# A change to a kernel

A Trainium2 kernel in raw Bass. Each change is traced through the code before it is run; then its result is given, and at the end why.

## The inputs

From the reference program:

~~~python
D_MODEL = 2048
BATCH = 1
SEQ = 256
DEPTH = 1
CHUNK = 64
EPS = 1e-6
NEG_INF = -1e30
D_MIX = D_MODEL
DIFF_WIDTH = D_MIX // 2
GMLP_WIDTH = D_MIX - DIFF_WIDTH
DIFF_HEADS = 8
DIFF_QK_DIM = DIFF_WIDTH // DIFF_HEADS // 2
DIFF_V_DIM = 2 * DIFF_QK_DIM
ROPE_DIMS = DIFF_QK_DIM // 4
ROPE_THETA = 500000.0
Q_BLOCK = 128
GMLP_GROUPS = 8
GMLP_GROUP_CH = GMLP_WIDTH // GMLP_GROUPS
GMLP_LEN = 128
Q_COLS = DIFF_HEADS * 2 * DIFF_QK_DIM
K_COLS = DIFF_HEADS * 2 * DIFF_QK_DIM
V_COLS = DIFF_HEADS * DIFF_V_DIM
U_COLS = GMLP_WIDTH
Z_COLS = GMLP_WIDTH
IN_COLS = Q_COLS + K_COLS + V_COLS + U_COLS + Z_COLS
PEER_HEADS = 8
PEER_N_KEYS = 128
PEER_N_EXPERTS = PEER_N_KEYS * PEER_N_KEYS
PEER_QUERY_DIM = 256
PEER_HALF = PEER_QUERY_DIM // 2
PEER_TOPK = 16
PEER_TOKEN_BLOCK = 128
kernel_name = "hymba_diffattn_gmlp_peer_block"
_drawn_inputs = setup_inputs
def setup_inputs(seed: int = 0) -> dict:
    key = jax.random.key(seed)
    ks = jax.random.split(key, 20)
    f32 = jnp.float32
    nrm = lambda k, shape, s: jax.random.normal(k, shape, f32) * s
    gain = lambda k, shape: 1.0 + 0.02 * jax.random.normal(k, shape, f32)
    return {
        "x": jax.random.normal(ks[0], (BATCH, SEQ, D_MODEL), f32),
        "mix_norm_g": gain(ks[1], (DEPTH, D_MODEL)),
        "w_in": nrm(ks[2], (DEPTH, D_MODEL, IN_COLS), D_MODEL ** -0.5),
        "lambda_q1": nrm(ks[3], (DEPTH, DIFF_QK_DIM), 0.1),
        "lambda_k1": nrm(ks[4], (DEPTH, DIFF_QK_DIM), 0.1),
        "lambda_q2": nrm(ks[5], (DEPTH, DIFF_QK_DIM), 0.1),
        "lambda_k2": nrm(ks[6], (DEPTH, DIFF_QK_DIM), 0.1),
        "subln_g": gain(ks[7], (DEPTH, DIFF_V_DIM)),
        "gmlp_z_norm_g": gain(ks[8], (DEPTH, GMLP_WIDTH)),
        "gmlp_w_s": nrm(ks[9], (DEPTH, GMLP_GROUPS, GMLP_LEN, GMLP_LEN), GMLP_LEN ** -0.5),
        "gmlp_b_s": gain(ks[10], (DEPTH, GMLP_GROUPS, GMLP_LEN)),
        "gmlp_out_g": gain(ks[11], (DEPTH, GMLP_WIDTH)),
        "w_out": nrm(ks[12], (DEPTH, D_MIX, D_MODEL), D_MIX ** -0.5),
        "ffn_norm_g": gain(ks[13], (DEPTH, D_MODEL)),
        "peer_w_q": nrm(ks[14], (DEPTH, D_MODEL, PEER_HEADS * PEER_QUERY_DIM), D_MODEL ** -0.5),
        "peer_sub_keys": nrm(ks[15], (DEPTH, PEER_HEADS, 2, PEER_N_KEYS, PEER_HALF), PEER_HALF ** -0.5),
        "peer_u": nrm(ks[16], (DEPTH, PEER_N_EXPERTS, D_MODEL), D_MODEL ** -0.5),
        "peer_v": nrm(ks[17], (DEPTH, PEER_N_EXPERTS, D_MODEL), 0.3),
        "final_norm_g": gain(ks[18], (D_MODEL,)),
    }
def setup_inputs(seed=0):
    import zlib
    import numpy as np
    out = dict(_drawn_inputs(seed))
    spreads = {}
    factors = {'lambda_q1': 3.294,
     'lambda_q2': 64.0,
     'subln_g': 12.623,
     'gmlp_z_norm_g': 21.557,
     'gmlp_b_s': 18.962,
     'gmlp_out_g': 10.647,
     'ffn_norm_g': 11.407,
     'final_norm_g': 8.046}
    for name, (base, spread) in spreads.items():
        noise = np.random.default_rng([zlib.crc32(name.encode()), seed]).standard_normal(out[name].shape)
        drawn = base * np.exp(spread * noise) if base else spread * noise
        out[name] = __import__('jax').numpy.asarray(drawn.astype(out[name].dtype))
    for name, factor in factors.items():
        out[name] = (out[name] * factor).astype(out[name].dtype)
    return out
~~~

## The kernel

This version passes the check below. Parts that the changes do not touch are left out, as marked.

~~~python
import math
import numpy as np
import concourse.bass as bass
from concourse import mybir
from contextlib import ExitStack
FP32 = mybir.dt.float32
FP32R = mybir.dt.float32r
U32 = mybir.dt.uint32
ALU = mybir.AluOpType
ACT = mybir.ActivationFunctionType
AX = mybir.AxisListType
P = 128
T, D = 256, 2048
TT = T // P
KT = D // P
HALF = D // 2
BANK = 512
HEADS, QK, VD = 8, 64, 128
ROT = 8
# ... lines 20 to 23 left out
PH, TOPK, NKEYS = 8, 16, 128
HC = 2 * PH
FLOOR = -3.0e38
NEG = -1e30
UNIT = 1024
N_PROJ, N_OUT, N_WQ = 5 * KT, 2 * KT, 2 * HC
OUT0 = N_PROJ
WQ0 = OUT0 + N_OUT
WQ_END = WQ0 + N_WQ
RAW_SLOTS, HI_SLOTS, LO_SLOTS = 4, 4, 2
# ... lines 34 to 45 stand in the diff
N_U, N_V = 2 * NKEYS, 2 * NKEYS
DT = HALF // P
Q_, K_, V_, Z_, U_ = range(5)
# ... lines 49 to 54 left out
PIECES = HC + 2 + PH + 2 * 7 + 1
PLAIN = set(range(HC)) | set(range(HC + 2, HC + 2 + PH))
# ... lines 57 to 90 stand in the diff
V_BANKS = (5, 6, 7, 3, 4, 2, 0, 1)
# ... lines 92 to 101 left out
def hybrid_peer_block(nc, x, w_in, w_out, wq_t, keys_t, u_t, peer_u, peer_v, ws_t, bs_t, gain_t, ffn_gain, z_gain,
                      final_gain, lambdas, rope, out):
    ctx = ExitStack()
    with ctx:
        base = (nc.sbuf_base + 63) // 64 * 64
        def at(name, off, shape, dt=FP32):
            return nc.alloc_sbuf_tensor_at(name, shape, dt, offset=base + off)
        def sem(name):
            return ctx.enter_context(nc.semaphore(name))
        KB = 1024
        store = at("store", 0, [P, NKEYS, ND])
        X = at("X", 0, [P, TT, D])
        GRP = at("GRP", 16 * KB, [P, 5, TT, HALF])
        MIX = at("MIX", 56 * KB, [P, TT, D])
        QT = at("QT", 72 * KB, [P, HEADS, T])
        KTr = at("KTr", 80 * KB, [P, HEADS, T])
        PR = at("PR", 88 * KB, [P, 2, 2, T])
        AM = at("AM", 92 * KB, [P, 2, T])
        AT = at("AT", 94 * KB, [P, 2, P])
# ... lines 121 to 126 left out
        WST = at("WST", 192 * KB, [P, GROUPS, P])
        LAMV = at("LAMV", 197 * KB, [P, 4, QK])
        ROPE = at("ROPE", 198 * KB, [P, 2, TT, ROT])
        SC = at("SC", 44 * KB, [P, TT, HC, NKEYS])
        QTQ = at("QTQ", 60 * KB, [P, HC, T])
# ... lines 132 to 140 left out
        ROWS = at("ROWS", 92 * KB, [P, 3, PH * TOPK])
        SPK = at("SPK", 94 * KB, [P, 3, PICKS], U32)
        KEYS = at("KEYS", 96 * KB, [P, HC, NKEYS])
# ... lines 144 to 150 stand in the diff
        FG = at("FG", 0, [P, D])
        FJ = at("FJ", 8 * KB, [P, HALF])
# ... lines 153 to 157 left out
        V_RAW = at("V_RAW", 128 * KB, [P, V_RING, UNIT])
# ... lines 159 to 170 stand in the diff
            t = at(name, off[0], shape, dt)
            off[0] += (n + 31) // 32 * 32
            return t
        SEL4 = at("SEL4", off[0] + 16 * ND, [P, NA])
# ... lines 175 to 181 stand in the diff
        IDENT = small("IDENT", [P, P])
        IOTA = small("IOTA", [P, NKEYS])
        GT = small("GT", [P, 3, KT])
        BS = small("BS", [P, GROUPS])
        SS = small("SS", [P, 12])
# ... lines 187 to 193 left out
        DOTS = small("DOTS", [P, 2, NG])
        PS = ctx.enter_context(nc.psum_tensor("PS", [P, 8, BANK], FP32))
# ... lines 196 to 198 left out
        spk_dram = nc.dram_tensor("spk_spill", [NS, 3, PICKS], U32).ap()
        raw_ready = [sem(f"raw_ready{i}") for i in range(RAW_SLOTS)]
        hi_ready, used = sem("hi_ready"), sem("used")
        lo_ready = [sem(f"lo_ready{i}") for i in range(LO_SLOTS)]
# ... lines 203 to 214 left out
        tr_done, tr_hi, tr_lo = sem("tr_done"), sem("tr_hi"), sem("tr_lo")
# ... lines 216 to 221 left out
        heads_ready = sem("heads_ready")
# ... lines 223 to 229 stand in the diff
        ring_ready = [sem(f"ring_ready{i}") for i in range(RING)]
        v_ready = [sem(f"v_ready{i}") for i in range(V_RING)]
        top_ready, low_dve, low_pool = sem("top_ready"), sem("low_dve"), sem("low_pool")
# ... lines 233 to 239 stand in the diff
        row_ready = [sem(f"row_ready{i}") for i in range(ROW_SLOTS)]
        halves, dots, dots_gelu, sel_ready = sem("halves"), sem("dots"), sem("dots_gelu"), sem("sel_ready")
# ... lines 242 to 316 left out
        def _(pool):
# ... lines 318 to 336 left out
            for n in range(BESIDE0 + 1, BESIDE1, 2):
                pool.wait_ge(hi_ready, n + 1)
                pool.wait_ge(used, n - (LO_SLOTS - 1))
                nc.gpsimd.tensor_tensor(LO[:, n % 2, :], RAW[:, n % 4, :], HI[:, n % 4, :].bitcast(FP32),
                                        ALU.subtract).then_inc(lo_ready[n % 2], 1)
            pool.wait_ge(x1_ready, 8)
            for tt in range(TT):
                pool.dma_start(x1_dram[tt * P:(tt + 1) * P, :], X[:, tt, :]).then_inc(x1_saved, 16)
# ... lines 345 to 354 stand in the diff
            pool.wait_ge(fgain_ready, 16 * 2)
            pool.wait_ge(xs_back, 16)
            for half in range(2):
                cols = slice(half * HALF, (half + 1) * HALF)
# ... lines 359 to 369 stand in the diff
                pool.wait_ge(top_ready, n + 1)
# ... lines 371 to 383 stand in the diff
                    pool.wait_ge(low_dve, LOW_COUNT[2 * j + 4])
                    low(2 * j + 5)
                if j == ROWS_SAVED_AT:
                    pool.wait_ge(spk, 1)
# ... lines 388 to 407 stand in the diff
            late += [(FG[:, c * BANK:(c + 1) * BANK], final_gain[:, c * BANK:(c + 1) * BANK].broadcast_to([P, BANK]), fg_ready)
                     for c in range(D // BANK)]
            for k in range(len(HALF_STEPS) + ROW_SLOTS, HALVES):
# ... lines 411 to 421 left out
        def _(act):
            def hi_part(slot):
                nc.scalar.activation(HI[:, slot, :], RAW[:, slot, :], ACT.Copy).then_inc(hi_ready, 1)
            def hi(n):
                act.wait_ge(raw_ready[n % 4], 16 * (n // RAW_SLOTS + 1))
# ... lines 427 to 436 stand in the diff
                    act.wait_ge(sums, n_sums[0])
# ... lines 438 to 442 left out
            def transposed_hi(kp, bank, count, gain):
                act.wait_ge(tr_done, count)
                for k in (2 * kp, 2 * kp + 1):
                    src = PS[:, bank, (k % 2) * T:(k % 2 + 1) * T]
                    ins = nc.scalar.activation(xT[:, k, 0, :], src, ACT.Copy, scale=GT[:, gain, k:k + 1])
# ... lines 448 to 557 left out
            nc.scalar.activation(XS[:, 1, HALF:D], X[:, 1, HALF:D], ACT.Copy, scale=SS[:, 9:10]).then_inc(xs_last, 1)
            for kp in range(KT // 2):
# ... lines 560 to 568 stand in the diff
                    act.wait_ge(used, WQ_END - HI_SLOTS + n + 1)
                else:
                    act.wait_ge(top_used, n - HI_SLOTS + 1)
                    act.wait_ge(low_pool if by_pool(n - HI_SLOTS) else low_dve, LOW_COUNT[n - HI_SLOTS])
                nc.scalar.activation(HI[:, n % HI_SLOTS, :], raw_of(n), ACT.Copy).then_inc(top_ready, 1)
            def gelu(j):
                act.wait_ge(summed, j + 1)
                if j < SPREAD0:
                    nc.scalar.activation(store[:, j, :], store[:, j, :], ACT.Gelu_apprx_tanh).then_inc(gelus, 1)
                    return
                t = gated(j)
# ... lines 580 to 590 stand in the diff
                act.wait_ge(picks_tr, o + 1)
                rows = S0 if tt else P
                nc.scalar.activation(EG[:, :, tt * P:tt * P + rows],
                                     PS[:, 7 - o, 0:3 * P].rearrange("p (a b) -> p a b", b=P)[:, :, 0:rows], ACT.Copy)                    .then_inc(picks_out, 1)
# ... lines 595 to 602 left out
            def put_gates(b):
                if b == 0:
                    act.wait_ge(spk_saved, 16)
                act.wait_ge(g_mul, b + 1)
                j0, t0 = SPREAD0 + b, b * TOKB
# ... lines 608 to 613 stand in the diff
                    act.wait_ge(low_used, N_U + 2 * (q - W_PAIRS) + 2)
                if 2 * q < NKEYS:
                    act.wait_ge(g_mul, N_BATCH)
                    act.wait_ge(g_done, N_BATCH)
                    if j + 1 >= SPREAD0:
                        act.wait_ge(landed, j + 1 - SPREAD0 + 1)
                if q == 1:
                    act.wait_ge(low_used, N_U - 1)
# ... lines 622 to 627 stand in the diff
                low_half_out(j)
# ... lines 629 to 633 left out
                if j != NKEYS - 2:
# ... lines 635 to 656 stand in the diff
                nc.scalar.activation(OUTB[:, i, ND:T], PS[:, V_BANKS[i], 2 * ND:2 * ND + NS], ACT.Copy)
                nc.scalar.activation(OUTA[:, i, ND:T], PS[:, V_BANKS[i], 2 * ND + NS:2 * ND + 2 * NS], ACT.Copy)\
# ... lines 659 to 678 left out
        def _(dve):
            chain = [0]
            v = nc.vector
            def link(ins):
                chain[0] += 1
                ins.then_inc(dve_chain, 1)
                dve.wait_ge(dve_chain, chain[0])
            def split(u):
                v.tensor_tensor(LO[:, u % 2, :], RAW[:, u % 4, :], HI[:, u % 4, :].bitcast(FP32),
                                ALU.subtract).then_inc(lo_ready[u % 2], 1)
            def lo(n):
                if BESIDE0 <= n < BESIDE1 and n % 2:
                    return
                dve.wait_ge(hi_ready, n + 1)
# ... lines 693 to 702 stand in the diff
                dve.wait_ge(tr_hi, count)
                for k in (2 * kp, 2 * kp + 1):
                    src = PS[:, bank, (k % 2) * T:(k % 2 + 1) * T]
                    hi_part = xT[:, k, 0, :].bitcast(FP32)
                    ins = v.scalar_tensor_tensor(xT[:, k, 1, :], src, GT[:, gain, k:k + 1], hi_part,
# ... lines 708 to 870 left out
            lo(WQ0)
            lo(WQ0 + 1)
            for kp in range(KT // 2):
# ... lines 874 to 894 stand in the diff
                v.max_index(places[:, 0:8], values[:, 0:8], row)
                link(v.match_replace(row, values[:, 0:8], row, FLOOR))
                link(v.max(values[:, 8:16], row))
                link(v.max_index(places[:, 8:16], values[:, 8:16], row))
# ... lines 899 to 908 stand in the diff
                heads = [slice(0, PH // 2), slice(PH // 2, PH)]
                for hs in heads:
                    link(v.tensor_tensor(CAND[:, hs], s1[:, hs].unsqueeze(3).broadcast_to(grid),
# ... lines 912 to 947 left out
            def piece():
                o = 0 if done[0] < PIECES else 1
# ... lines 950 to 955 stand in the diff
# ... lines 956 to 965 left out
            def sum_halves(j):
# ... lines 967 to 971 left out
                v.tensor_tensor(dst.rearrange("p (q c) -> p q c", q=TMP_ROWS),
                                PS[:, j % S_BANKS, 0:ND].rearrange("p (q c) -> p q c", q=TMP_ROWS), TMPL, ALU.add).then_inc(summed, 1)
            def one_hots(b):
# ... lines 975 to 987 stand in the diff
                dve.wait_ge(gelus, j0)
                part = store[:, 0:j0, t0:t0 + TOKB]
                v.tensor_tensor(part, part, PS[:, G_BANK + b % 2, 0:TOKB * NKEYS]
                                .rearrange("p (t j) -> p j t", t=TOKB)[:, 0:j0, :], ALU.mult).then_inc(g_mul, 1)
            def land(j):
                dve.wait_ge(gelus, j + 1)
                dve.wait_ge(g_put, min(N_BATCH, j + 1 - SPREAD0))
# ... lines 995 to 1021 stand in the diff
# ... lines 1022 to 1026 left out
            for j in range(NKEYS):
# ... lines 1028 to 1040 left out
                if 0 <= b + 1 < N_BATCH:
                    assert done == [PIECES, PIECES]
# ... lines 1043 to 1050 stand in the diff
                dve.wait_ge(half_done, DT * half + i + 1)
                v.tensor_reduce(dst[:, i, 0:ND], PS[:, V_BANKS[i], 0:2 * ND].rearrange("p (a t) -> p t a", a=2), AX.X, ALU.add)\
                    .then_inc(flushed, 1)
            for u in range(N_V):
                if u % 2 == 0:
# ... lines 1056 to 1059 left out
                            flush(0, i, OUTA)
# ... lines 1061 to 1078 stand in the diff
            def add_out(c, tt, count):
                dve.wait_ge(out_tr, count)
                cols = slice(c * BANK, (c + 1) * BANK)
# ... lines 1082 to 1107 left out
        def _(pe):
# ... lines 1109 to 1135 left out
            def column_unit(u, bank, low_ready, ready=None):
                def tile(kk):
                    return (KT // 2) * (u % 2) + kk, slice(kk * P, (kk + 1) * P)
                def high_part(kk):
                    k, cols = tile(kk)
                    if ready:
                        ready(k)
                    return mm(PS[:, bank, :], HI[:, u % 4, cols], xT[:, k].rearrange("p a t -> p (a t)"),
                              start=k == 0, stop=k == KT - 1)
                for kk in range(7):
                    high_part(kk)
                low_ready()
                for kk in range(8):
                    k, cols = tile(kk)
                    if ready:
                        ready(k)
                    mm(PS[:, bank, 0:T], LO[:, u % 2, cols], xT[:, k, 0, :], start=False, stop=False)
                high_part(7).then_inc(used, 1)
            def x_part(k, part):
                return lambda tt: xT[:, k, part, tt * P:(tt + 1) * P]
            def high_ready(n):
                pe.wait_ge(hi_ready, n + 1)
            def low_ready(n):
                return lambda: pe.wait_ge(lo_ready[n % 2], n // 2 + 1)
# ... lines 1160 to 1272 left out
            for tt in range(TT):
                for k, n in ((KT - 2, WQ0 - 2), (KT - 1, WQ0 - 1)):
                    for c in range(2):
# ... lines 1276 to 1278 left out
                        ins = mm(dst, x_part(k, 1)(tt), HI[:, n % 4, cols], start=False, stop=k == KT - 1)
# ... lines 1280 to 1284 left out
            for tt, half in ((0, 0), (0, 1), (1, 0), (1, 1)):
                if tt and half:
                    pe.wait_ge(xs_last, 1)
# ... lines 1288 to 1310 stand in the diff
                pe.wait_ge(picks, o + 1)
# ... lines 1312 to 1325 stand in the diff
                    last.then_inc(sc_done, 1)
            def low_wait(n):
                pe.wait_ge(low_pool if by_pool(n) else low_dve, LOW_COUNT[n])
            def score_high(n, kk):
                j, half = divmod(n, 2)
# ... lines 1331 to 1333 left out
            def score_low(n, kk):
                j, half = divmod(n, 2)
# ... lines 1336 to 1338 left out
            for n in range(N_U):
# ... lines 1340 to 1346 left out
                for kk in range(DT):
                    ins = score_high(n, kk)
                ins.then_inc(top_used, 1)
                if n:
                    low_wait(n - 1)
# ... lines 1352 to 1359 stand in the diff
                if n % 2 and 0 <= j - 1 - SPREAD0 < N_BATCH:
                    spread(j - 1 - SPREAD0)
            low_wait(N_U - 1)
            for kk in range(DT):
                ins = score_low(N_U - 1, kk)
            ins.then_inc(low_used, 1)
            def value_high(v, i):
                return mm(PS[:, V_BANKS[i], 0:2 * ND].rearrange("p (a t) -> p a t", a=2),
                          HI[:, v % HI_SLOTS, i * P:(i + 1) * P], weights_of(v),
                          start=v % NKEYS == 0, stop=False)
# ... lines 1370 to 1380 stand in the diff
            pe.wait_ge(g_put, N_BATCH)
            def last_unit(v, half):
                low_wait(N_U + v - 1)
                low_wait(N_U + v)
                for i in range(DT):
                    ins = value_high(v, i)
                    if i == DT - 1:
                        ins.then_inc(top_used, 1)
                    ins = value_low(v - 1, i)
                    if i == DT - 1:
                        ins.then_inc(low_used, 1)
                    ins = value_low(v, i)
# ... lines 1393 to 1399 stand in the diff
            for v in range(N_V):
                half, j = divmod(v, NKEYS)
# ... lines 1402 to 1407 left out
                for i in range(DT):
# ... lines 1409 to 1412 left out
                    ins = value_high(v, i)
                ins.then_inc(top_used, 1)
                if j:
                    low_wait(N_U + v - 1)
                    for i in range(DT):
                        ins = value_low(v - 1, i)
# ... lines 1419 to 1427 stand in the diff
                for i in range(4):
                    last = nc.tensor.transpose(PS[:, V_BANKS[g], i * P:(i + 1) * P], src[:, i0 + i, tt * P:(tt + 1) * P],
# ... lines 1430 to 1465 left out
~~~

## The check

Each version is built for the chip and then run in the instruction-level simulator with its race detector on. The run must end, and the outputs must be finite and agree with the reference within bounds. A version can fail by a data race, a semaphore race, a deadlock, NaN or inf, wrong values, a read of memory that it has not written, or a refusal by the build. The simulator fills memory that was never written with NaN and refuses most reads of bytes that still belong to an earlier tile.

## Change 1, to the kernel above

~~~diff
--- before.py
+++ after.py
@@ -34,12 +34,14 @@
 RING = 6
 V_RING = 10
 V_PLACE = [8, 9, 4, 5, 6, 7, 0, 1, 2, 3]
-NA, NB_ = 32, 16
+NA, NB_ = 32, 24
 NS = NA + NB_
 ND = T - NS
-GROUPS_A, GROUPS_B = P * NA // P, P * NB_ // P
+PICKS = PH * TOPK
+ROWS_A, ROWS_B = P // NA, P // NB_
+PB = ROWS_B * NB_
+GROUPS_A, GROUPS_B = PICKS // ROWS_A, -(-PICKS // ROWS_B)
 NG = GROUPS_A + GROUPS_B
-PICKS = PH * TOPK
 ROW_SLOTS = 3
 TMP_ROWS = 8
 S0 = ND - P
@@ -57,34 +59,42 @@
 ROOTS_AT = (24, 27)
 BANK0 = (0, 4, 0, 4, 4)
 TILE_ORDER = (1, 0)
-CHOICE0 = 2
-GATES_AT = (20, 48)
-PICKS_AT = (31, 58)
-ROWS_SAVED_AT, ROWS_BACK_AT = 32, 35
+EARLY = 12
+CHOICE0 = 1
+def piece_steps():
+    steps, j = [-1] * EARLY, CHOICE0
+    while len(steps) < 2 * PIECES:
+        steps += [j] * min(2 - j % 2, 2 * PIECES - len(steps))
+        j += 1
+    return steps
+PIECE_STEPS = piece_steps()
+PIECE_COUNT = {j: PIECE_STEPS.count(j) for j in range(NKEYS)}
+PLAIN_STEP = {j: PIECE_COUNT[j] > 0 and all(k % PIECES in PLAIN for k in range(2 * PIECES) if PIECE_STEPS[k] == j)
+              for j in range(NKEYS)}
+BEST_PIECE = HC + 2 + PH
+GATES_AT = tuple(PIECE_STEPS[o * PIECES + BEST_PIECE] + 1 for o in range(TT))
+PICKS_AT = tuple(PIECE_STEPS[o * PIECES + PIECES - 1] + 2 for o in range(TT))
+ROWS_SAVED_AT, ROWS_BACK_AT = PICKS_AT[0] + 1, PICKS_AT[0] + 4
 TOKB = 4
 N_BATCH = ND // TOKB
-SPREAD0 = 60
+SPREAD0 = PICKS_AT[1] + 2
 SPREAD_END = SPREAD0 + N_BATCH
 FIRST_WEIGHTS_AT = SPREAD_END + 2
-def piece_counts():
-    counts, plain, k = {}, {}, 0
-    for j in range(CHOICE0, NKEYS):
-        n = min(2 - j % 2, 2 * PIECES - k)
-        counts[j] = n
-        plain[j] = n > 0 and all((k + i) % PIECES in PLAIN for i in range(n))
-        k += n
-    assert k == 2 * PIECES
-    return counts, plain
-PIECE_COUNT, PLAIN_STEP = piece_counts()
 HALVES = 4 * NG
-HALF_STEPS = list(range(40, SPREAD0, 3)) + list(range(SPREAD0, SPREAD_END, 2)) + list(range(SPREAD_END, NKEYS - 7))
+ROOM = [j for j in range(ROWS_BACK_AT + 3, SPREAD0) if PIECE_COUNT[j] == 0 or PLAIN_STEP[j]]
+HALF_STEPS = sorted(ROOM + [j for j in range(SPREAD0, SPREAD_END) if j % 4] + list(range(SPREAD_END, NKEYS - 7))
+                    + list(range(SPREAD_END, NKEYS - 7, 4)))
 FREE_UNITS = [u for u in range(9, 250) if u not in (NKEYS - 2, NKEYS - 1)]
 HALF_UNITS = [FREE_UNITS[i * len(FREE_UNITS) // (HALVES - len(HALF_STEPS))] for i in range(HALVES - len(HALF_STEPS))]
-LAST_DOT = HALF_UNITS[2 * NG - 1 - len(HALF_STEPS)]
-FIRST_B_DOT = HALF_UNITS[2 * GROUPS_A - len(HALF_STEPS)]
-FIRST_B_SUM = HALF_UNITS[2 * NG + 2 * GROUPS_A - len(HALF_STEPS)]
+A_DOTS, A_SUMS = 2 * GROUPS_A, 4 * GROUPS_A
+B_DOTS, B_SUMS = A_SUMS + 2 * GROUPS_B, A_SUMS + 4 * GROUPS_B
+A_GELU_AT = HALF_STEPS[A_DOTS - 1]
+B_GELU_AT = HALF_UNITS[B_DOTS - 1 - len(HALF_STEPS)]
+def half_of(k):
+    if k < A_SUMS:
+        return k < A_DOTS, k % A_DOTS // 2, k % 2
+    return k < B_DOTS, GROUPS_A + (k - A_SUMS) % (2 * GROUPS_B) // 2, k % 2
 SEL_A_AT = 2 * NKEYS - 4
-assert 0 < FIRST_B_DOT and LAST_DOT < NKEYS - 1 and FIRST_B_SUM >= NKEYS + 62
 GATHERED = {j: (ROW_SLOTS if j >= ROWS_BACK_AT else 0) + sum(i < j for i in HALF_STEPS) for j in range(NKEYS)}
 S_BANKS = 3
 G_BANK = 3
@@ -144,7 +154,6 @@
         XT0 = 112 * KB
         xT = at("xT", XT0, [P, KT, 2, T], FP32R)
         HOLES = at("HOLES", XT0, [P, 2 * KT, T])[:, :, ND:T]
-        ONE2 = HOLES[:, 16:32, 0:32]
         TMPL = HOLES[:, 16 - TMP_ROWS:16, 0:ND // TMP_ROWS]
         OUTA = at("OUTA", XT0 + 8 * KB, [P, DT, T])
         X1R = at("X1R", 20 * KB, [P, TT, D])
@@ -159,12 +168,12 @@
         V_LO = at("V_LO", 128 * KB, [P, V_RING, UNIT], FP32R)
         HI = at("HI", 168 * KB, [P, HI_SLOTS, UNIT], FP32R)
         X4 = at("X4", 184 * KB, [P, D])
-        X8 = at("X8", XT0 + 8 * KB, [P, D])
+        X8 = at("X8", 104 * KB, [P, D])
         ACC4 = at("ACC4", 184 * KB, [P, D])
-        ACC8 = at("ACC8", 40 * KB, [P, D])
+        ACC8 = at("ACC8", 104 * KB, [P, D])
         FGAIN = at("FGAIN", 192 * KB, [P, D])
-        PICKED = [at("PICKED0", 192 * KB, [P, HALF]), at("PICKED1", 196 * KB, [P, HALF]), at("PICKED2", 104 * KB, [P, HALF])]
-        PK4 = at("PK4", 108 * KB, [P, 3, NG], U32)
+        PICKED = [at("PICKED0", 192 * KB, [P, HALF]), at("PICKED1", 196 * KB, [P, HALF]), at("PICKED2", 100 * KB, [P, HALF])]
+        ONE = at("ONE", 108 * KB, [P, 2, TOKB, NKEYS])
         off = [200 * KB]
         def small(name, shape, dt=FP32):
             n = 4 * int(np.prod(shape[1:]))
@@ -175,7 +184,8 @@
         SEL8 = at("SEL8", off[0] + 16 * ND + 4 * NA, [P, NB_])
         W0 = at("W0", off[0], [P, 2, 2, ND], FP32R)
         EG = small("EG", [P, 3, ND])
-        ONE1 = small("ONE1", [P, TOKB, NKEYS])
+        off[0] = 200 * KB + 16 * ND + 4 * NS
+        PK4 = small("PK4", [P, 3, NG], U32)
         W1 = at("W1", XT0, [P, 2, 2, ND], FP32R)
         W2 = at("W2", XT0 + 16 * ND, [P, 2, 2, ND], FP32R)
         WHL = [W0, W1, W2]
@@ -223,7 +233,8 @@
         at_done, at_out, pv_done, pv_out = sem("at_done"), sem("at_out"), sem("pv_done"), sem("pv_out")
         x1_ready, x1_saved, x1_back = sem("x1_ready"), sem("x1_saved"), sem("x1_back")
         tile_out = sem("tile_out")
-        keys_ready = sem("keys_ready")
+        keys_ready = [sem(f"keys_ready{i}") for i in range(4)]
+        cleared = sem("cleared")
         sc_done, sc_out = sem("sc_done"), sem("sc_out")
         best_ready, gexp = sem("best_ready"), sem("gexp")
         picks, picks_tr, picks_out = sem("picks"), sem("picks_tr"), sem("picks_out")
@@ -233,7 +244,7 @@
         top_used, low_used = sem("top_used"), sem("low_used")
         summed, gelus, landed = sem("summed"), sem("gelus"), sem("landed")
         copied = sem("copied")
-        ones, g_done, g_mul, g_put = sem("ones"), sem("g_done"), sem("g_mul"), sem("g_put")
+        compared, ones, g_done, g_mul, g_put = sem("compared"), sem("ones"), sem("g_done"), sem("g_mul"), sem("g_put")
         xs_saved, fgain_ready, xs_back = sem("xs_saved"), sem("fgain_ready"), sem("xs_back")
         x4_scaled, xg_saved, x4_ready, x8_ready = sem("x4_scaled"), sem("xg_saved"), sem("x4_ready"), sem("x8_ready")
         spk, spk_saved, spk_back = sem("spk"), sem("spk_saved"), sem("spk_back")
@@ -345,10 +356,19 @@
             pool.wait_ge(rows_ready, 5)
             pool.wait_ge(xs_last, 1)
             pool.dma_start(xs_dram, XS[S0:P, TT - 1, :]).then_inc(xs_saved, 16)
+            nc.gpsimd.memset(DOTS[:], 0.0).then_inc(cleared, 1)
+            pool.wait_ge(cleared, 1)
+            nc.gpsimd.memset(PK4[96:P, :, NG - 2:NG], 0).then_inc(cleared, 1)
+            def keys(q):
+                pool.dma_start(KEYS[:, 4 * q:4 * q + 4, :], keys_t[:, 4 * q:4 * q + 4, :]).then_inc(keys_ready[q], 16)
+            pool.wait_ge(used, WQ0 + 1)
+            keys(0)
             pool.wait_ge(used, WQ0 + 2)
             for half in range(2):
                 cols = slice(half * HALF, (half + 1) * HALF)
                 pool.dma_start(FGAIN[:, cols], ffn_gain[:, cols].broadcast_to([P, HALF])).then_inc(fgain_ready, 16)
+            pool.wait_ge(used, WQ0 + 5)
+            keys(1)
             pool.wait_ge(xs_saved, 16)
             pool.wait_ge(used, WQ0 + 6)
             pool.dma_start(X4[0:NS, :], xs_dram).then_inc(xs_back, 16)
@@ -359,11 +379,11 @@
                 nc.gpsimd.tensor_tensor(X4[0:NS, cols], X4[0:NS, cols], FGAIN[0:NS, cols], ALU.mult).then_inc(x4_scaled, 1)
             pool.wait_ge(x4_scaled, 2)
             pool.dma_start(xg_dram, X4[0:NS, :]).then_inc(xg_saved, 16)
-            for q in range(4):
-                pool.wait_ge(used, WQ0 + 14 + 2 * q)
-                pool.dma_start(KEYS[:, 4 * q:4 * q + 4, :], keys_t[:, 4 * q:4 * q + 4, :]).then_inc(keys_ready, 16)
+            for q in (2, 3):
+                pool.wait_ge(used, WQ0 + 8 * q - 3)
+                keys(q)
             pool.wait_ge(xg_saved, 16)
-            for r in range(P // NA):
+            for r in range(ROWS_A):
                 pool.wait_ge(used, WQ0 + 22 + 2 * r)
                 pool.dma_start(X4[r * NA:(r + 1) * NA, :], xg_dram[0:NA, :]).then_inc(x4_ready, 16)
             def low(n):
@@ -371,13 +391,14 @@
                 nc.gpsimd.tensor_tensor(low_of(n), raw_of(n), HI[:, n % HI_SLOTS, :].bitcast(FP32), ALU.subtract)\
                     .then_inc(low_pool, 1)
             def gather(k):
-                table = peer_u if k < 2 * NG else peer_v
-                g, half = k % (2 * NG) // 2, k % 2
+                dot, g, half = half_of(k)
+                table = peer_u if dot else peer_v
                 if k >= ROW_SLOTS:
                     pool.wait_ge(halves, k - ROW_SLOTS + 1)
-                pool.indirect_dma_start(PICKED[k % ROW_SLOTS][:], None,
+                rows = P if g < GROUPS_A else PB
+                pool.indirect_dma_start(PICKED[k % ROW_SLOTS][0:rows, :], None,
                                         table.rearrange("e (a c) -> (e a) c", a=2),
-                                        bass.IndirectOffsetOnAxis(PK4[:, half, g:g + 1], 0))\
+                                        bass.IndirectOffsetOnAxis(PK4[0:rows, half, g:g + 1], 0))\
                     .then_inc(row_ready[k % ROW_SLOTS], 16)
             for j in range(NKEYS):
                 if by_pool(2 * j + 5):
@@ -388,20 +409,22 @@
                     pool.dma_start(spk_dram, SPK[S0:P, :, :]).then_inc(spk_saved, 16)
                 if j == ROWS_BACK_AT:
                     pool.wait_ge(spk_saved, 16)
-                    for r in range(P // NA):
+                    for r in range(ROWS_A):
                         pool.dma_start(PK4[r * NA:(r + 1) * NA, :, 0:GROUPS_A],
                                        spk_dram[0:NA, :, r * GROUPS_A:(r + 1) * GROUPS_A]).then_inc(spk_back, 16)
-                    for r in range(P // NB_):
-                        pool.dma_start(PK4[r * NB_:(r + 1) * NB_, :, GROUPS_A:NG],
-                                       spk_dram[NA:NS, :, r * GROUPS_B:(r + 1) * GROUPS_B]).then_inc(spk_back, 16)
-                    pool.wait_ge(spk_back, 16 * (P // NA + P // NB_))
+                    pool.wait_ge(cleared, 2)
+                    for r in range(ROWS_B):
+                        first, n = r * GROUPS_B, min(GROUPS_B, PICKS - r * GROUPS_B)
+                        pool.dma_start(PK4[r * NB_:(r + 1) * NB_, :, GROUPS_A:GROUPS_A + n],
+                                       spk_dram[NA:NS, :, first:first + n]).then_inc(spk_back, 16)
+                    pool.wait_ge(spk_back, 16 * (ROWS_A + ROWS_B))
                 for k in range(GATHERED.get(j - 1, 0), GATHERED.get(j, 0)):
                     gather(k)
             for k in range(GATHERED[NKEYS - 1], len(HALF_STEPS) + ROW_SLOTS):
                 gather(k)
             pool.wait_ge(low_used, N_U)
             pool.wait_ge(summed, NKEYS)
-            for r in range(P // NB_):
+            for r in range(ROWS_B):
                 pool.dma_start(X8[r * NB_:(r + 1) * NB_, :], xg_dram[NA:NS, :]).then_inc(x8_ready, 16)
             late = [(X1R[:, tt, c * BANK:(c + 1) * BANK], x1_dram[tt * P:(tt + 1) * P, c * BANK:(c + 1) * BANK], x1_back)
                     for tt in range(TT) for c in range(D // BANK)]
@@ -427,10 +450,6 @@
                 if n >= HI_SLOTS:
                     act.wait_ge(used, n - (HI_SLOTS - 1))
                 hi_part(n % 4)
-            def hi_at(it, per, u):
-                act.wait_ge(raw_ready[u % 4], it * (4 * per) + 16 * (u // 4 + 1))
-                act.wait_ge(used, it * per + (u - (HI_SLOTS - 1)))
-                hi_part(u % 4)
             n_sums = [0]
             def squares(src, col, junk):
                 if n_sums[0]:
@@ -560,9 +579,15 @@
                 transposed_hi(kp, kp, 16 + kp + 1, 1)
             hi(WQ0 + 2)
             hi(WQ0 + 3)
-            with act.Fori(0, N_WQ // 4 - 1) as i:
-                for r in range(4):
-                    hi_at(i, 4, WQ0 + 4 + r)
+            def pair_scores_out(q):
+                act.wait_ge(sc_done, q + 1)
+                nc.scalar.activation(SC[:, TILE_ORDER[0], 2 * q:2 * q + 2, :],
+                                     PS[:, 4 + q // 2, q % 2 * 2 * NKEYS:(q % 2 + 1) * 2 * NKEYS]
+                                     .rearrange("p (a b) -> p a b", b=NKEYS), ACT.Copy).then_inc(sc_out, 1)
+            for m in range(4, N_WQ):
+                hi(WQ0 + m)
+                if m >= 9 and m % 4 == 1:
+                    pair_scores_out((m - 9) // 4)
             def top(n):
                 act.wait_ge(landing(n), 16 * landings(n))
                 if n < HI_SLOTS:
@@ -580,11 +605,10 @@
                 if t < ND:
                     nc.scalar.activation(store[:, j, t:ND], TMP[:, t:ND], ACT.Gelu_apprx_tanh)
                 nc.scalar.activation(TMP[:, 0:t], TMP[:, 0:t], ACT.Gelu_apprx_tanh).then_inc(gelus, 1)
-            def first_scores_out(o):
-                tt = TILE_ORDER[o]
+            def tile_scores_out():
                 for b in range(4):
-                    act.wait_ge(sc_done, 4 * o + b + 1)
-                    nc.scalar.activation(SC[:, tt, 4 * b:4 * b + 4, :],
+                    act.wait_ge(sc_done, HC // 2 + b + 1)
+                    nc.scalar.activation(SC[:, TILE_ORDER[1], 4 * b:4 * b + 4, :],
                                          PS[:, 4 + b, :].rearrange("p (a b) -> p a b", b=NKEYS), ACT.Copy).then_inc(sc_out, 1)
             def picks_to_rows(o):
                 tt = TILE_ORDER[o]
@@ -608,6 +632,12 @@
                 nc.scalar.activation(store[:, j0:NKEYS, t0:t0 + TOKB],
                                      PS[:, G_BANK + b % 2, 0:TOKB * NKEYS].rearrange("p (t j) -> p j t", t=TOKB)[:, j0:NKEYS, :],
                                      ACT.Copy).then_inc(g_put, 1)
+            def gates_into(b):
+                act.wait_ge(compared, b + 1)
+                for i in range(TOKB):
+                    t = b * TOKB + i
+                    ins = nc.scalar.activation(ONE[:, 1, i, :], ONE[:, 1, i, :], ACT.Copy, scale=EG[:, 2, t:t + 1])
+                ins.then_inc(ones, 1)
             def weights_hi(q):
                 j = 2 * q % NKEYS
                 if q >= W_PAIRS:
@@ -622,6 +652,7 @@
                 nc.scalar.activation(WHL[q % W_PAIRS][:, :, 0, :], store[:, j:j + 2, :], ACT.Copy).then_inc(w_hi, 1)
             for n in range(4):
                 top(n)
+            pair_scores_out(6)
             for j in range(NKEYS):
                 if j == 0:
                     top(4)
@@ -635,22 +666,31 @@
                     top(2 * j + 6)
                 if 0 <= j - SPREAD0 < N_BATCH:
                     put_gates(j - SPREAD0)
-                if j in (2, 4):
-                    first_scores_out(j // 2 - 1)
+                if 0 <= j + 1 - SPREAD0 < N_BATCH:
+                    gates_into(j + 1 - SPREAD0)
+                if j == 0:
+                    pair_scores_out(7)
+                if j == 2:
+                    tile_scores_out()
                 if j in GATES_AT:
                     gates_exp(GATES_AT.index(j))
                 if j in PICKS_AT:
                     picks_to_rows(PICKS_AT.index(j))
                 if j == FIRST_WEIGHTS_AT:
                     weights_hi(0)
+                if j == A_GELU_AT:
+                    act.wait_ge(dots, 1)
+                    nc.scalar.activation(DOTS[:, 0, 0:GROUPS_A], DOTS[:, 0, 0:GROUPS_A], ACT.Gelu_apprx_tanh)\
+                        .then_inc(dots_gelu, 1)
             for v in range(N_V):
                 if v % 2 == 0 and v + 4 < N_V:
                     weights_hi(v // 2 + 2)
                 if v + 5 < N_V:
                     top(N_U + v + 5)
-                if v == LAST_DOT:
-                    act.wait_ge(dots, 1)
-                    nc.scalar.activation(DOTS[:, 0, :], DOTS[:, 0, :], ACT.Gelu_apprx_tanh).then_inc(dots_gelu, 1)
+                if v == B_GELU_AT:
+                    act.wait_ge(dots, 2)
+                    nc.scalar.activation(DOTS[:, 0, GROUPS_A:NG], DOTS[:, 0, GROUPS_A:NG], ACT.Gelu_apprx_tanh)\
+                        .then_inc(dots_gelu, 1)
             nc.scalar.activation(GM[:, 2, 0:1], GM[:, 1, 0:1], ACT.Sqrt).then_inc(warm, 1)
             for i in range(DT):
                 act.wait_ge(flushed, DT + i + 1)
@@ -693,10 +733,6 @@
                 if n >= LO_SLOTS:
                     dve.wait_ge(used, n - (LO_SLOTS - 1))
                 split(n)
-            def lo_at(it, per, u):
-                dve.wait_ge(hi_ready, it * per + (u + 1))
-                dve.wait_ge(used, it * per + (u - (LO_SLOTS - 1)))
-                split(u)
             def mean(dst, src, n):
                 v.tensor_scalar(dst, src, 1.0 / n, EPS, ALU.mult, ALU.add).then_inc(means, 1)
             def transposed_lo(kp, bank, count, gain):
@@ -874,21 +910,6 @@
                 transposed_lo(kp, kp, 16 + kp + 1, 1)
             def add_halves(dst, bank):
                 v.tensor_reduce(dst, PS[:, bank, :].rearrange("p (a t) -> p t a", a=2), AX.X, ALU.add).then_inc(tile_out, 1)
-            def query_pair(i):
-                for r in range(4):
-                    lo_at(i, 4, WQ0 + 2 + r)
-                    if r % 2:
-                        dve.wait_ge(used, i * 4 + (WQ0 + r + 1))
-                        add_halves(QTQ[:, bass.ds(i * 2 + r // 2, 1), :].rearrange("p a t -> p (a t)"), r // 2)
-            with dve.Fori(0, N_WQ // 4 - 1) as i:
-                query_pair(i)
-            for r in range(4):
-                m = WQ_END - 4 + r
-                if r < 2:
-                    lo(m + 2)
-                if r % 2:
-                    dve.wait_ge(used, m + 1)
-                    add_halves(QTQ[:, HC - 2 + r // 2, :], r // 2)
             grid = [P, PH // 2, TOPK, TOPK]
             def top16(row, values, places):
                 link(v.max(values[:, 0:8], row))
@@ -899,10 +920,10 @@
             def choice(o):
                 tt = TILE_ORDER[o]
                 for c in range(HC):
-                    dve.wait_ge(sc_out, 4 * o + c // 4 + 1)
+                    dve.wait_ge(sc_out, HC // 2 + c // 4 + 1 if o else c // 2 + 1)
                     top16(SC[:, tt, c, :], S16[:, tt, c, :], I16[:, tt, c, :])
                     yield
-                dve.wait_ge(sc_out, 4 * TT)
+                dve.wait_ge(sc_out, HC // 2 + 4)
                 link(v.tensor_copy(I16F[:, tt], I16[:, tt]))
                 s1, s2 = S16[:, tt, 0:HC:2, :], S16[:, tt, 1:HC:2, :]
                 lists = I16F[:, tt, 0:HC:2, :], I16F[:, tt, 1:HC:2, :]
@@ -950,6 +971,16 @@
                 if done[o] < PIECES:
                     next(pieces[o])
                     done[o] += 1
+            dve.wait_ge(xs_saved, 16)
+            for m in range(2, N_WQ + 2):
+                if m < N_WQ:
+                    lo(WQ0 + m)
+                c = (m - 3) // 2
+                if m % 2 and c >= 0:
+                    dve.wait_ge(used, WQ0 + 2 * c + 2)
+                    add_halves(QTQ[:, c, :], c % 2)
+                if m % 2 == 0 and 0 <= (m - 8) // 2 < EARLY:
+                    piece()
             def low_pair(v):
                 if v >= N_V:
                     return
@@ -975,13 +1006,10 @@
                 if b == 0:
                     dve.wait_ge(picks_out, TT)
                 dve.wait_ge(g_done, b)
-                v.tensor_tensor(ONE1[:], IOTA[:].unsqueeze(1).broadcast_to([P, TOKB, NKEYS]),
-                                EG[:, 0, b * TOKB:(b + 1) * TOKB].unsqueeze(2).broadcast_to([P, TOKB, NKEYS]), ALU.is_equal)
-                for i in range(TOKB):
-                    t = b * TOKB + i
-                    ins = v.tensor_scalar(ONE2[:, 4 * i:4 * i + 4, :], IOTA[:].rearrange("p (q c) -> p q c", q=4),
-                                          EG[:, 1, t:t + 1], EG[:, 2, t:t + 1], ALU.is_equal, ALU.mult)
-                ins.then_inc(ones, 1)
+                t0 = b * TOKB
+                v.tensor_tensor(ONE[:], IOTA[:].unsqueeze(1).unsqueeze(1).broadcast_to([P, 2, TOKB, NKEYS]),
+                                EG[:, 0:2, t0:t0 + TOKB].unsqueeze(3).broadcast_to([P, 2, TOKB, NKEYS]), ALU.is_equal)\
+                    .then_inc(compared, 1)
             def apply_gates(b):
                 dve.wait_ge(g_done, b + 1)
                 j0, t0 = SPREAD0 + b, b * TOKB
@@ -995,27 +1023,37 @@
                 t = gated(j)
                 v.tensor_tensor(store[:, j, 0:t], store[:, j, 0:t], TMP[:, 0:t], ALU.mult).then_inc(landed, 1)
             def half_rows(k):
-                half = k % 2
-                g = k % (2 * NG) // 2
+                dot, g, half = half_of(k)
                 cols = slice(half * HALF, (half + 1) * HALF)
-                rows = PICKED[k % ROW_SLOTS][:]
+                np_ = P if g < GROUPS_A else PB
+                rows = PICKED[k % ROW_SLOTS][0:np_, :]
                 dve.wait_ge(row_ready[k % ROW_SLOTS], 16 * (k // ROW_SLOTS + 1))
-                if k < 2 * NG:
+                gates = PK4[:, 2, :].bitcast(FP32)
+                if k in (A_DOTS, B_DOTS):
+                    cols_g = slice(0, GROUPS_A) if k == A_DOTS else slice(GROUPS_A, NG)
+                    dve.wait_ge(dots_gelu, 1 if k == A_DOTS else 2)
+                    link(v.tensor_tensor(DOTS[:, 0, cols_g], DOTS[:, 0, cols_g], gates[:, cols_g], ALU.mult))
+                if dot:
                     if k == 0:
-                        dve.wait_ge(x4_ready, 16 * (P // NA))
-                    if k == 2 * GROUPS_A:
-                        dve.wait_ge(x8_ready, 16 * (P // NB_))
+                        dve.wait_ge(cleared, 2)
+                        dve.wait_ge(x4_ready, 16 * ROWS_A)
+                    if k == A_SUMS:
+                        dve.wait_ge(x8_ready, 16 * ROWS_B)
                     x_rows = X4 if g < GROUPS_A else X8
-                    ins = v.tensor_tensor_reduce(rows, rows, x_rows[:, cols], 1.0, 0.0, ALU.mult, ALU.add,
-                                                 DOTS[:, half, g:g + 1])
+                    ins = v.tensor_tensor_reduce(rows, rows, x_rows[0:np_, cols], 1.0, 0.0, ALU.mult, ALU.add,
+                                                 DOTS[0:np_, half, g:g + 1])
                 else:
-                    acc = (ACC4 if g < GROUPS_A else ACC8)[:, cols]
+                    acc = (ACC4 if g < GROUPS_A else ACC8)[0:np_, cols]
                     if g in (0, GROUPS_A):
-                        ins = v.tensor_scalar(acc, rows, DOTS[:, 0, g:g + 1], None, ALU.mult)
+                        ins = v.tensor_scalar(acc, rows, DOTS[0:np_, 0, g:g + 1], None, ALU.mult)
                     else:
                         dve.wait_ge(halves, k - 1)
-                        ins = v.scalar_tensor_tensor(acc, rows, DOTS[:, 0, g:g + 1], acc, ALU.mult, ALU.add)
+                        ins = v.scalar_tensor_tensor(acc, rows, DOTS[0:np_, 0, g:g + 1], acc, ALU.mult, ALU.add)
                 ins.then_inc(halves, 1)
+                if k in (A_DOTS - 1, B_DOTS - 1):
+                    cols_g = slice(0, GROUPS_A) if k == A_DOTS - 1 else slice(GROUPS_A, NG)
+                    dve.wait_ge(halves, k + 1)
+                    v.tensor_tensor(DOTS[:, 0, cols_g], DOTS[:, 0, cols_g], DOTS[:, 1, cols_g], ALU.add).then_inc(dots, 1)
             def weights_lo(q):
                 dve.wait_ge(w_hi, q + 1)
                 j, pair = 2 * q % NKEYS, WHL[q % W_PAIRS]
@@ -1043,8 +1081,9 @@
                     one_hots(b + 1)
                 if b >= 0:
                     land(j)
-                if j in HALF_STEPS:
-                    half_rows(HALF_STEPS.index(j))
+                for k in range(len(HALF_STEPS)):
+                    if HALF_STEPS[k] == j:
+                        half_rows(k)
                 if j == FIRST_WEIGHTS_AT:
                     weights_lo(0)
             def flush(half, i, dst):
@@ -1061,18 +1100,12 @@
                     low_pair(u + 4)
                 if u == 0:
                     dve.wait_ge(ones, N_BATCH)
-                    for sel, n in ((SEL4, NA), (SEL8, NB_)):
-                        v.tensor_reduce(sel[:], IDENT[:].rearrange("p (s t) -> p t s", t=n), AX.X, ALU.add)\
+                    for sel, n, rows in ((SEL4, NA, P), (SEL8, NB_, PB)):
+                        v.tensor_reduce(sel[:], IDENT[:, 0:rows].rearrange("p (s t) -> p t s", t=n), AX.X, ALU.add)\
                             .then_inc(sel_ready, 1)
                 if u in HALF_UNITS:
                     k = len(HALF_STEPS) + HALF_UNITS.index(u)
-                    if k == 2 * NG:
-                        dve.wait_ge(dots_gelu, 1)
-                        link(v.tensor_tensor(DOTS[:, 0, :], DOTS[:, 0, :], PK4[:, 2, :].bitcast(FP32), ALU.mult))
                     half_rows(k)
-                    if k == 2 * NG - 1:
-                        dve.wait_ge(halves, 2 * NG)
-                        v.tensor_tensor(DOTS[:, 0, :], DOTS[:, 0, :], DOTS[:, 1, :], ALU.add).then_inc(dots, 1)
             for i in range(DT):
                 flush(1, i, OUTB)
             dve.wait_ge(x1_back, 16 * TT * D // BANK)
@@ -1288,23 +1321,28 @@
                 else:
                     pe.wait_ge(rows_ready, 2 + 2 * tt + half + 1)
                 transpose_tiles(XS, range(8 * half, 8 * half + 8), 4 * half, tt)
-            def query_pair(i, first=False):
-                for r in range(4):
-                    pe.wait_ge(hi_ready, i * 4 + (WQ0 + r + 1))
-                    if r % 2 == 0 and not first:
-                        pe.wait_ge(tile_out, i * 2 + (r // 2 - 1))
-                    column_unit(r, r // 2, lambda: pe.wait_ge(lo_ready[r % 2], i * 2 + ((WQ0 + r) // 2 + 1)),
-                                (lambda k: pe.wait_ge(tr_lo, 16 + max(2, k // 2 + 1))) if first and r < 2 else None)
-            query_pair(0, first=True)
-            with pe.Fori(1, N_WQ // 4) as i:
-                query_pair(i)
+            def pair_scores(q):
+                pe.wait_ge(tile_out, 2 * q + 2)
+                pe.wait_ge(keys_ready[q // 2], 16)
+                for c in (2 * q, 2 * q + 1):
+                    last = mm(PS[:, 4 + c // 4, (c % 4) * NKEYS:(c % 4 + 1) * NKEYS],
+                              QTQ[:, c, TILE_ORDER[0] * P:(TILE_ORDER[0] + 1) * P], KEYS[:, c, :], start=True, stop=True)
+                last.then_inc(sc_done, 1)
+            for m in range(N_WQ):
+                n = WQ0 + m
+                high_ready(n)
+                if m >= 4 and m % 2 == 0:
+                    pe.wait_ge(tile_out, m // 2 - 1)
+                column_unit(n, m // 2 % 2, low_ready(n),
+                            (lambda k: pe.wait_ge(tr_lo, 16 + max(2, k // 2 + 1))) if m < 2 else None)
+                if m >= 5 and m % 4 == 1:
+                    pair_scores((m - 5) // 4)
             def spread(b):
                 pe.wait_ge(ones, b + 1)
                 if b > 1:
                     pe.wait_ge(g_put, b - 1)
                 for t in range(TOKB):
-                    last = mm(PS[:, G_BANK + b % 2, t * NKEYS:(t + 1) * NKEYS].rearrange("p (q c) -> p q c", q=4),
-                              ONE1[:, t, :], ONE2[:, 4 * t:4 * t + 4, :],
+                    last = mm(PS[:, G_BANK + b % 2, t * NKEYS:(t + 1) * NKEYS], ONE[:, 0, t, :], ONE[:, 1, t, :],
                               start=True, stop=True)
                 last.then_inc(g_done, 1)
             def picks_transposed(o):
@@ -1312,14 +1350,10 @@
                 for r in range(3):
                     last = nc.tensor.transpose(PS[:, 7 - o, r * P:(r + 1) * P], ROWS[:, r, :], IDENT[:])
                 last.then_inc(picks_tr, 1)
-            def key_scores(o):
-                tt = TILE_ORDER[o]
-                if not o:
-                    pe.wait_ge(tile_out, HC)
-                    pe.wait_ge(keys_ready, 16 * 4)
+            def tile_scores():
+                tt = TILE_ORDER[1]
                 for b in range(4):
-                    if o:
-                        pe.wait_ge(sc_out, b + 1)
+                    pe.wait_ge(sc_out, 2 * b + 2)
                     for c in range(4 * b, 4 * b + 4):
                         last = mm(PS[:, 4 + b, (c % 4) * NKEYS:(c % 4 + 1) * NKEYS], QTQ[:, c, tt * P:(tt + 1) * P],
                                   KEYS[:, c, :], start=True, stop=True)
@@ -1352,8 +1386,10 @@
                     for kk in range(DT):
                         ins = score_low(n - 1, kk)
                     ins.then_inc(low_used, 1)
-                if n in (3, 7):
-                    key_scores(n // 4)
+                if n == 1:
+                    pair_scores(7)
+                if n == 3:
+                    tile_scores()
                 for o in range(TT):
                     if n == 2 * PICKS_AT[o] + 1:
                         picks_transposed(o)
@@ -1370,11 +1406,11 @@
             def value_low(v, i):
                 return mm(PS[:, V_BANKS[i], 0:ND], low_of(N_U + v)[:, i * P:(i + 1) * P],
                           weights_of(v)[:, 0, :], start=False, stop=v % NKEYS == NKEYS - 1)
-            def gathered_out(i, acc, sel, at0, n, last):
+            def gathered_out(i, acc, sel, rows, at0, n, last):
                 for h in range(2):
                     d = (1 - h) * DT + i
                     c = 2 * ND + h * NS + at0
-                    ins = mm(PS[:, V_BANKS[i], c:c + n], acc[:, d * P:(d + 1) * P], sel[:], start=last, stop=last)
+                    ins = mm(PS[:, V_BANKS[i], c:c + n], acc[0:rows, d * P:(d + 1) * P], sel[0:rows, :], start=last, stop=last)
                 return ins
             pe.wait_ge(picks_out, TT)
             pe.wait_ge(g_mul, N_BATCH)
@@ -1393,7 +1429,7 @@
                     if half:
                         if i == 0:
                             pe.wait_ge(halves, HALVES)
-                        ins = gathered_out(i, ACC8, SEL8, NA, NB_, True)
+                        ins = gathered_out(i, ACC8, SEL8, PB, NA, NB_, True)
                     ins.then_inc(half_done, 1)
                 pe.wait_ge(half_done, DT * (half + 1))
                 pe.sem_inc(low_used, 1)
@@ -1419,9 +1455,9 @@
                     ins.then_inc(low_used, 1)
                 if v == SEL_A_AT:
                     pe.wait_ge(sel_ready, 2)
-                    pe.wait_ge(halves, HALVES - 2 * GROUPS_B)
+                    pe.wait_ge(halves, A_SUMS)
                     for i in range(DT):
-                        gathered_out(i, ACC4, SEL4, 0, NA, False)
+                        gathered_out(i, ACC4, SEL4, P, 0, NA, False)
             for g, (c, tt) in enumerate(OUT_ORDER):
                 src, i0 = (OUTA, 4 * c) if c < 2 else (OUTB, 4 * c - DT)
                 pe.wait_ge(rows_out, max(g + 1, i0 + 4))
~~~

### Trace

1. Hunks in order.
- Constants: NB_ 16→24, ROWS_A/ROWS_B/PB, GROUPS_B; piece timetable, HALF_STEPS, `half_of`, two gelu points.
- Buffers: ONE2 removed; X8 and ACC8 to 104 KB; PICKED2 to 100 KB; ONE at 108 KB; PK4 into the small area, replacing ONE1.
- Semaphores: `keys_ready` ×4, `cleared`, `compared`.
- Pool: memsets of DOTS and part of PK4, earlier keys, 120-row gathers, five B blocks.
- ACT: unrolled query loop, `pair_scores_out`, `gates_into`, two gelus.
- DVE: unrolled queries with 12 early pieces, one compare for ONE, new `half_rows`, SEL8 over 120 columns.
- PE: `pair_scores` (banks 4–7), `tile_scores`, spread from ONE, `gathered_out` with a row count.

2. Constants. NS=56, ND=200, S0=72, ROWS_A=4, ROWS_B=5, PB=120, GROUPS_A=32, GROUPS_B=26, NG=58, HALVES=232, N_BATCH=50. PIECES=41. Seventy pieces follow the 12 early ones: j=1 takes one, pairs of steps take three, ending at j=47. GATES_AT=(11,39), PICKS_AT=(22,49), SPREAD0=51, SPREAD_END=101. PSUM columns end at 2·200+2·56=512, which fits. TMPL is 25 wide inside a 56-wide hole.

3. Half schedule. ROOM is 29,30,33..37,48,49,50: 10 steps. Spread gives 37, the tail 20+5, so len(HALF_STEPS)=72. A_DOTS=64, A_SUMS=128, B_DOTS=180, B_SUMS=232. A_GELU_AT=HALF_STEPS[63]=113; B_GELU_AT is HALF_UNITS[107]=170. `half_of(64)` gives a sum with g=0, `half_of(128)` a B dot with g=32, `half_of(180)` a B sum with g=32. All fit.

4. Can the gelus deadlock? ACT at j=113 waits `dots` 1, raised by DVE at j=113 after half 63; DVE first waits `dots_gelu` 1 at k=64, j=114. At v=170 ACT issues `top(N_U + v + 5)` before waiting `dots` 2, raised in DVE u=170. No cycle on the printed lines.

5. Query loop. DVE at m=8 issues `lo(WQ0+8)` then piece 0, which waits `sc_out` 1. ACT gives it after hi(WQ0+9), needing `used` WQ0+6; PE gives `sc_done` 1 after unit 5, needing `tile_out` 2 from DVE m=5 and keys 0. Piece 4 at m=16 needs `sc_out` 3, given at ACT m=17 after hi(WQ0+17), needing `used` WQ0+14. Piece 11 at m=30 needs 6, given at ACT m=29. No cycle. `keys(3)` waits `used` WQ0+21, before PE needs it at m=29.

6. PSUM bank sharing: q and q+1 share a bank for even q. Can PE write q=1 while ACT reads q=0 in bank 4? PE waits `tile_out` 4, raised by DVE at m=9, after piece 0 waited `sc_out` 1. Ordered. q=3 and q=5 close likewise through pieces 4 and 8 at m=16 and 24.

7. Bank 7, q=6 against q=7. ACT reads with `pair_scores_out(6)` after `top(3)`. PE writes with `pair_scores(7)` at n=1, waiting only `tile_out` 16 and keys 3. DVE has no piece at m=32, so `tile_out` 16 implies only `sc_out` 6. n=1 needs only the first tops and low 0, which come before the ACT read. No printed wait orders them. The columns are disjoint (0–255, 256–511), but the Trainium skill's PSUM page guards by bank and quadrant. Lines 1340–1346 are left out and might hold a wait. By time PE has three groups of eight matmuls before the write while ACT has one conversion and a copy, so this is possible rather than certain.

8. `tile_scores` waits `sc_out` 2b+2, so each bank 4+b is read before rewriting. ACT serves `pair_scores_out(7)` at j=0; the tops around it need at most `top_used` 3, before PE's n=3 work. Closed.

9. ONE: [P,2,4,128] fp32 is 4 KB at 108–112 KB. DVE writes after `g_done` b, ACT scales after `compared` b+1, PE waits `ones` b+1. EG is ready through `picks_out` 2. At j=51 ACT needs `compared` 2; DVE compares batch 1 after spread 0. `spread` waits `g_put` b-1 for its bank. Closed.

10. X8 at 104–112 KB overlaps ONE; its DMA waits `low_used` N_U, after the last spread on PE. ACC8 replaces X8 at k=180, after `dots_gelu` 2, after every B dot. PICKED2 overlaps KEYS only at 100–104 KB, whose last reads come before j=26. Whether early keys collide with XS cannot be told: its address is left out.

11. PK4: 200 KB+3200+224=200 KB+3424, 696 bytes, beyond W0, SEL4 and SEL8. Writers: A DMAs write columns 0–31 on all 128 rows. B blocks write rows 0–23, 24–47, 48–71, 72–95 at columns 32–57 and rows 96–119 at 32–55 (first=104, n=24). The memset covers rows 96–127 at columns 56–57. A gathers take all 128 rows and B gathers take rows 0–119 only, so all indices are written.

12. Which reader takes rows 120–127? At k=180: `link(v.tensor_tensor(DOTS[:, 0, cols_g], DOTS[:, 0, cols_g], gates[:, cols_g], ALU.mult))` with cols_g=32..57 and `gates = PK4[:, 2, :].bitcast(FP32)`. It spans all 128 partitions. Rows 120–127, columns 32–55 of PK4 plane 2 have no writer under that name. ONE1, formerly at most of these bytes, is gone.

13. Does the DOTS memset rescue it? It makes DOTS rows 120–127 zero for the add and gelu, but the gate operand is still read, and 0·NaN is NaN. Later uses take `DOTS[0:np_, ...]` with np_=120, so the result would not reach an output; the read itself remains. Only a left-out early tensor over 200 KB+3424 could have put finite bytes there.

14. SEL8 sums IDENT[:,0:120] as 5×24, giving p%24==t; the matmul uses 120 rows of ACC8, all written. `gathered_out` A waits `halves` 128, B waits 232. Closed.

15. Ranking: the bank 7 pair is earlier but loosely timed and depends on hidden waits. The multiply at k=180 reads 24 gate words on each of eight partitions on every schedule, with no printed writer. The forecast is a read of never-written memory, tempered by aliases that cannot be seen.

Verdict before the run: it reads memory that it has not written, or goes out of bounds (chance of passing: 44 in 100).

### Result

The version failed with a data race.

~~~text
PsumBankConflict: PSUM bank conflict (core 0): PE WRITE(PS) and the earlier Activation READ(PS) both use PSUM bank 7, partitions 0-31, and nothing orders them: the earlier instruction is Activation instruction #317 and engine PE is only synchronized with Activation instructions through #314.
Prior Instruction I-3439 : ACT Activation wait:S[sc_done]>=7 out=[dt.float32@SC_67_set+3584:[[4096, 128], [1, 256]]] in=[dt.float32@PS_set+3584:[[4096, 128], [1, 256]], 0, 1, 0] func=ActivationFunctionType.Copy  update:S[sc_out]++1
Current Instruction I-13704 :  PE Matmult wait:S[keys_ready3]>=16 out=[dt.float32@PS_set+3840:[[4096, 128], [1, 128]]] in=[dt.float32@KEYS_80_set+1792:[[2048, 128], [1, 128]], dt.float32@QTQ_68_set+3712:[[4096, 128], [1, 128]]] start_tensor_calc=True stop_tensor_calc=True tile_size=(128, 128) tile_position=(0, 0) 
~~~

## Trying a fix

Step 7 found it: Activation #317, waiting `sc_done` 7, is `pair_scores_out(6)`; the PE write at +3840 is `pair_scores(7)`. The latter must wait `sc_out` 7; pieces cover earlier pairs. Steps 12–13's separate unwritten gate rows are cut to `np_`.

~~~diff
--- before.py
+++ after.py
@@ -1033,5 +1033,5 @@
                     cols_g = slice(0, GROUPS_A) if k == A_DOTS else slice(GROUPS_A, NG)
                     dve.wait_ge(dots_gelu, 1 if k == A_DOTS else 2)
-                    link(v.tensor_tensor(DOTS[:, 0, cols_g], DOTS[:, 0, cols_g], gates[:, cols_g], ALU.mult))
+                    link(v.tensor_tensor(DOTS[0:np_, 0, cols_g], DOTS[0:np_, 0, cols_g], gates[0:np_, cols_g], ALU.mult))
                 if dot:
                     if k == 0:
@@ -1388,4 +1388,5 @@
                     ins.then_inc(low_used, 1)
                 if n == 1:
+                    pe.wait_ge(sc_out, 7)
                     pair_scores(7)
                 if n == 3:
~~~

The seventh `sc_out` completes the bank 7 read before PE writes there. ACT reaches it after `top(3)`, which needs only query units already finished and landings, so no printed cycle arises. The eighth increment needs `sc_done` 8, raised after the wait, so the count is safe. The gate product now covers 128 rows for A and 120 for B, all written. Left-out aliases of early KEYS, ONE and X8, and other later hazards, remain the risk. Chance of passing: 62 in 100.

The patched version passed the check.

The run confirms that the patched version, not run on a chip, is free of the bank conflict in the simulator. The wait is a cure: `pair_scores(7)` can no longer start beside the copy of pair 6, and the rest of the change stays. The `np_` hunk is sound on the printed lines, but no run tested it alone, so its need is not proven.

## Why change 1 failed

The deciding rule is from the Trainium skill's PSUM page and the message: two engines on one bank and quadrant must be ordered, even at disjoint columns. Before the change, ACT read a bank only after PE had written all four of its score groups, and the second tile's `key_scores` waited `sc_out` b+1 before rewriting that bank. On a chip an overlap raises `PSUM_COLLISION` and can corrupt the read; how often it would overlap is not run.

The trace in hindsight. Step 7 found this pair with the right bank, columns and semaphore counts, then went wrong at "this is possible rather than certain". It weighed the race by estimated time, where the checker asks for an ordering. Among the printed waits, the first on PE that reaches the needed `sc_out` count is in `tile_scores`, at `n == 3`, after the write. Step 15 therefore ranked an earlier unordered access below the later multiply at k=180, and forecast a read of never-written memory.

The second finding, in steps 12 and 13, is sound on the printed lines, since the multiply spans all partitions and rows 120–127 of those gate columns have no writer under that name. The failing run stopped earlier, so neither run shows whether that read would be refused. The patched version leaves those rows out of the multiply. The recounted schedule numbers (12 early pieces, 72 half steps, k=64 at j=114, unit 170) hold.

To carry over. When two engines access the same PSUM bank and quadrant, follow the waits from the earlier access to the later one, directly or through a third engine, and check the last pairs too, where the schedule that ordered the others has ended. A pair that no chain of waits orders counts as a race whatever the estimated timing or columns.
